# A change to a kernel

A Trainium2 kernel in raw Bass. Each change is traced through the code before it is run; then its result is given, and at the end why.

## The inputs

From the reference program:

~~~python
D_MODEL = 1024
BATCH = 1
SEQ = 256
DEPTH = 1
ROPE_THETA = 500000.0
NORM_EPS = 1e-6
BLOCK_Q = 128
MLA_HEADS = 8
MLA_NOPE_DIM = 64
MLA_ROPE_DIM = 32
MLA_QK_DIM = MLA_NOPE_DIM + MLA_ROPE_DIM
MLA_V_DIM = 64
MLA_Q_RANK = 384
MLA_KV_RANK = 256
MLA_WIDTH = MLA_HEADS * MLA_V_DIM
DIFF_HEADS = 4
DIFF_HEAD_DIM = 64
DIFF_V_DIM = 2 * DIFF_HEAD_DIM
DIFF_ROT_DIM = DIFF_HEAD_DIM // 4
DIFF_QK_WIDTH = DIFF_HEADS * 2 * DIFF_HEAD_DIM
DIFF_WIDTH = DIFF_HEADS * DIFF_V_DIM
N_BRANCHES = 2
IN_SIZES = (MLA_Q_RANK, MLA_KV_RANK, MLA_ROPE_DIM, DIFF_QK_WIDTH, DIFF_QK_WIDTH, DIFF_WIDTH, N_BRANCHES * D_MODEL)
IN_WIDTH = MLA_Q_RANK + MLA_KV_RANK + MLA_ROPE_DIM + 2 * DIFF_QK_WIDTH + DIFF_WIDTH + N_BRANCHES * D_MODEL
FFN_HIDDEN = ((-(-8 * D_MODEL // 3) + 255) // 256) * 256
GRID_W = 64
CTX_LEN = 256
D_MIX = D_MODEL
D_POOL = D_MIX // 2
POOL_WINDOWS = (2, 4, 8, 16)
POOL_GW = D_POOL // len(POOL_WINDOWS)
D_ATTN = D_MIX - D_POOL
NA_HEADS = 8
NA_KH_MAX = 8
def setup_inputs(seed=0):
    out = dict(first_inputs(seed))
    for name, value in second_inputs(seed + 1).items():
        if name != "x":
            out[name + "_2"] = value
    return out
def setup_inputs(seed=0):
    import zlib
    import numpy as np
    out = dict(_drawn_inputs(seed))
    spreads = {}
    factors = {'norm_mix_g': 2.706,
     'b_gate': 2.768,
     'mla_q_norm_g': 8.0,
     'mla_kv_norm_g': 8.0,
     'diff_lambda_k1': 8.0,
     'diff_lambda_q2': 8.0,
     'diff_subln_g': 5.108,
     'norm_ffn_g': 3.403,
     'ada_b_2': 4.395,
     'norm1_g_2': 4.705,
     'pool_scale_2': 2.796,
     'na_rpb_2': 8.0,
     'norm2_g_2': 8.6}
    for name, (base, spread) in spreads.items():
        noise = np.random.default_rng([zlib.crc32(name.encode()), seed]).standard_normal(out[name].shape)
        drawn = base * np.exp(spread * noise) if base else spread * noise
        out[name] = jnp.asarray(drawn.astype(out[name].dtype))
    for name, factor in factors.items():
        out[name] = (out[name] * factor).astype(out[name].dtype)
    return out
~~~

## The kernel

This version passes the check below. Parts that the changes do not touch are left out, as marked.

~~~python
import math
import numpy as np
import concourse.bass as bass
from concourse import mybir
from concourse.alu_op_type import AluOpType as ALU
F32 = mybir.dt.float32
F32R = mybir.dt.float32r
U32 = mybir.dt.uint32
I32 = mybir.dt.int32
BF16 = mybir.dt.bfloat16
ACT = mybir.ActivationFunctionType
AXX = mybir.AxisListType.X
P = 128
D = 1024
T = 256
NT = T // P
DC = D // P
# ... lines 18 to 39 left out
N_COLS = _at
# ... lines 41 to 43 left out
N_CONST = K_FREQ + N_FREQ
RING_SLOTS = 5
BLOCK = 1024
SLOT = 2 * BLOCK
# ... lines 48 to 50 left out
HID_BUFS = 3
ADA_FFN_BUFS, ADA_BUFS = 4, 7
SELECT_ORDER = "HDHHDHHDHHDHEDEEDEEDEEDEEDEE"
# ... lines 54 to 57 left out
OFF = dict(
    gates_T=0, dq=4096, dk=5120, dv=6144, lat=7168, qm=8512, kv=10048, km=12096, lat_hi=13632, lat_lo=14912,
    qm_T=16192, km_T=18240, dq_T=20288, dk_T=21312, o_mla=22336, o_diff=23360,
    xres=24384, xs=26432, score_bufs=26432, prob_T=28480, rope_tmp=29504, rope=30016, small=30304, posi=52288, turns=52296,
    oa_hi=7168, oa_lo=8192, ob_hi=9216, ob_lo=10240, merged=16192, merged_hi=12096, merged_lo=14144,
    c_rows=30688, ada_junk=(51520, 52344), gate_diag=4096, ada_bufs=(0, 1024, 2048, 3072, 47104, 48128, 49152),
    ctx_hi=8192, ctx_lo=10240, zx=12288, zc=16384, q_T=18432, k_T=19456, kc_T=20480, attn=21504, pooled_T=22528,
    mix_hi=0, mix_lo=2048, g1row=5120, g2row=30720, gated=18432, band=6144, pool_w=23552, shifted=28480,
# ... lines 66 to 72 stand in the diff
        self.sem, self.count, self.fixed = sem, 0, order is not None
        self.number = {key: n + 1 for n, key in enumerate(order or ())}
    def at(self, *key):
        return self.sem, self.number[key]
    def inc(self, *key):
        self.count += 1
        if self.fixed:
            assert self.number[key] == self.count, (key, self.count)
        else:
            self.number[key] = self.count
        return self.sem, 1
# ... lines 84 to 86 left out
    def wait_ge(self, sem, value):
        if value > self.passed.get(id(sem), 0):
            self.eng.wait_ge(sem, value)
            self.passed[id(sem)] = value
class Pair:
    def __init__(self, hi, lo):
        self.hi, self.lo = hi, lo
    def part(self, i, n):
        return Pair(self.hi[:, i:i + n, :], self.lo[:, i:i + n, :])
class Block:
    def __init__(self, key, src, kc, n, split):
        self.key, self.src, self.kc, self.n, self.split = key, src, kc, n, split
N_UNITS = NKEYS * NKEYS // UNIT
N_FFN = FFN // UNIT
EARLY_BESIDE_SELECT = SELECT_ORDER.count("E")
# ... lines 102 to 107 stand in the diff
V_LAG = HID_BUFS - 1
UNIT_ORDER = [v for e in range(EARLY) for v in (EARLY + e, e)] + list(range(2 * EARLY, N_UNITS))
def ring_plan(a, parked_x, parked_g2):
    plan = []
    def panel(key, w, rows, c0, n):
        step = 2 if n > UNIT else 4
        for k0 in range(0, rows // P, step):
            kc = min(step, rows // P - k0)
            src = w[k0 * P:(k0 + kc) * P, c0:c0 + n].rearrange("(c p) n -> p c n", p=P)
            plan.append(Block(key, src, kc, n, True))
    def rows_of(key, w, r0):
        for c0 in (0, 512):
            plan.append(Block(key, w[r0:r0 + 2 * P, c0:c0 + 512].rearrange("(c p) n -> p c n", p=P), 2, 512, True))
    def plain(key, src, kc, n, before=0):
        plan.insert(len(plan) - before, Block(key, src, kc, n, False))
# ... lines 123 to 162 left out
    for at in range(N_UNITS + V_LAG):
# ... lines 164 to 175 left out
def expert_matrix_order():
    n_blocks, q = 2 * EARLY_BESIDE_G, 0
    for b in range(n_blocks):
        yield "u", EARLY_BESIDE_SELECT + b // 2, b % 2
        if b == G_FROM // 2 - 1:
            yield "picks", 0, 0
        while q * (n_blocks - G_FROM) < (b + 1 - G_FROM) * N_G:
            yield "G", q, 0
            q += 1
# ... lines 185 to 187 left out
        for what, n in (("scores", i), ("exp", i - 1), ("turn", i - 2), ("values", i - 3)):
# ... lines 189 to 206 left out
def build(nc, a, out, parked_x, parked_g2, parked_units):
    from contextlib import ExitStack
    ctx = ExitStack()
    with ctx:
        sem = lambda name: ctx.enter_context(nc.semaphore(name))
        def place(name, words, dt=F32, offset=None):
            o = OFF[name] if offset is None else offset
            return nc.alloc_sbuf_tensor_at("sb_" + name, [P, words], dt, offset=SBUF_BASE + 4 * o)[:, :]
        def by_chunk(t, w=T):
            return t.rearrange("p (c t) -> p c t", t=w)
        def token_buf(name, width):
            return place(name, NT * width).rearrange("p (t d) -> p t d", t=NT)
        def pair(name, chunks_):
            hi, lo = (place(f"{name}_{w}", chunks_ * T, F32R) for w in ("hi", "lo"))
            return Pair(by_chunk(hi), by_chunk(lo))
        plan = ring_plan(a, parked_x, parked_g2)
        span = {}
        for i, b in enumerate(plan):
            span.setdefault(b.key, []).append(i)
        R = RING_SLOTS
        ring = [dict(full=place(f"slot{i}", SLOT, F32, OFF["ring"] + i * SLOT),
                     raw=place(f"raw{i}", BLOCK, F32, OFF["ring"] + i * SLOT),
                     lo=place(f"lo{i}", BLOCK, F32R, OFF["ring"] + i * SLOT),
# ... lines 230 to 232 left out
        lo_done = [sem(f"lo{s}_done") for s in range(R)]
# ... lines 234 to 246 left out
        def cut_of(i, what):
            return flat_of(i, what).rearrange("p (c n) -> p c n", c=plan[i].kc)
        def in_slot(i):
            return slot_in[i % R], 16 * (i // R + 1)
        def hi_of(i):
            return hi_done[i % R], split_no[i]
        def lo_of(i):
            return lo_done[i % R], split_no[i]
        slot_freed, release = [0] * R, {}
        def frees(i):
            s = i % R
            slot_freed[s] += 1
            release[i] = [(slot_free[s], slot_freed[s])]
            return slot_free[s], 1
        banks = [ctx.enter_context(nc.psum_tensor(f"bank{i}", [P, 512], F32)) for i in range(8)]
        bank_full = [sem(f"bank{b}_full") for b in range(8)]
        bank_free = [sem(f"bank{b}_free") for b in range(8)]
        use_of, n_used, idle_banks = {}, [0] * 8, list(range(8))
        def psum(*key):
            return banks[use_of[key][0]]
        def full(*key):
            b, n = use_of[key]
            return bank_full[b], n + 1
        def freed(*key):
            b, n = use_of[key]
            return bank_free[b], n + 1
        def fills(*key):
            return bank_full[use_of[key][0]], 1
        def gives(*key):
            return bank_free[use_of[key][0]], 1
# ... lines 277 to 279 left out
        units = [("ffn", u) for u in range(N_FFN)] + [("peer", at) for at in range(N_UNITS)]
        att_items = [("causal", i) for i in range(32)] + [("na", i) for i in range(16)]
        squared = Events(sem("squared"))
        rms_done = Events(sem("rms_done"), pairs_of(("x",)) + [("lat", 0), ("lat", 1), ("lat", 2), ("lat", 3), ("od", 0)]
                          + pairs_of(("ffn", "ctx", "mid", "mix", "peer", "end")))
        mean_done = Events(sem("mean_done"))
        scaled = [Events(sem(f"scaled{t}"), pairs_of(NORMS, 2)) for t in range(NT)]
        chunk_lo = Events(sem("chunk_lo"), pairs_of(SHIFTED, 4))
        normed = Events(sem("normed"), pairs_of(("mid", "end")))
        hi_out = Events(sem("hi_out"))
        trig = Events(sem("trig"))
        angle = Events(sem("angle"), [("sin",), ("cos",)])
        lam_step = Events(sem("lam_step"), [("dots",), ("minus",)])
        lam_exp, silu_c = Events(sem("lam_exp")), Events(sem("silu_c"))
        gate_diag = Events(sem("gate_diag"), [("g1",), ("g2",)])
        lat_scaled = Events(sem("lat_scaled"), [(t, j) for t in range(NT) for j in range(2)])
        rope_done = Events(sem("rope_done"), pairs_of(("kpe", "dq", "dk", "qm")))
        km_nope = Events(sem("km_nope"), [(t,) for t in range(NT)])
        km_pe = Events(sem("km_pe"), [(t,) for t in range(NT)])
        att_max, att_exp, att_inv = (Events(sem(n), att_items) for n in ("att_max", "att_exp", "att_inv"))
# ... lines 300 to 305 stand in the diff
        hid_gated = Events(sem("hid_gated"), units[N_FFN:])
        hid_hi = Events(sem("hid_hi"))
        hid_lo = Events(sem("hid_lo"), units)
        x5_pool, x5_dve = (Events(sem(n), [(t,) for t in range(NT)]) for n in ("x5_pool", "x5_dve"))
        best_done = Events(sem("best_done"))
        cand_done = Events(sem("cand_done"), [(h,) for h in range(PE_H)])
        places_eq = Events(sem("places_eq"))
        places_done = Events(sem("places_done"), [(h,) for h in range(PE_H - 1)])
        picked = Events(sem("picked"), [(h,) for h in range(PE_H)] + [("weight",)])
        top_exp, top_sub = Events(sem("top_exp")), Events(sem("top_sub"), [()])
        hot_eq, hot_done = Events(sem("hot_eq"), [(q,) for q in range(N_G)]), Events(sem("hot_done"), [(q,) for q in range(N_G)])
        x6_pool = Events(sem("x6_pool"), [(h,) for h in range(2)])
# ... lines 318 to 324 left out
        hid_in = [sem(f"hid{i}_in") for i in range(HID_BUFS)]
        act_self, dve_self, pool_self = (Events(sem(f"{n}_self")) for n in ("act", "dve", "pool"))
        const, cols, stat, pick_T = place("const", N_CONST), place("cols", N_COLS), place("stat", 490), place("pick_T", 3 * T)
        xres, posi = place("xres", NT * D), place("posi", NT, I32)
        n_stat = [0]
        def stat_col(n=1):
# ... lines 331 to 333 left out
            return stat[:, o:o + n]
        def col(name, c, n=1):
            o, m = COLS[name]
            assert c + n <= m
            return cols[:, o + c:o + c + n]
        ident = const[:, K_IDENT:K_IDENT + P]
        ones = const[:, K_ONES:K_ONES + P]
        iota = const[:, K_IOTA:K_IOTA + P]
        mask = const[:, K_MASK:K_MASK + 2 * P]
        freq = const[:, K_FREQ:K_FREQ + N_FREQ]
# ... lines 344 to 347 left out
        xs = token_buf("xs", D)
        half = stat_col()
        rms = {}
        for s in ("x", "lat", "od", "ffn", "ctx", "mid", "mix", "peer", "end"):
            for t in range(4 if s == "lat" else 1 if s == "od" else NT):
                n = NT * DIFF_H if s == "od" else 1
                rms[s, t] = tuple(stat_col(n) for _ in range(3))
# ... lines 355 to 360 stand in the diff
        rope_w, rope_tmp, turns = place("rope", 6 * nf), place("rope_tmp", 512), place("turns", nf, I32)
        ang, red, tmp, sin_t, cos_t, nturn = (rope_w[:, i * nf:(i + 1) * nf] for i in range(6))
        lam_s, lam_e, lam_neg, lam_junk = stat_col(2), stat_col(2), stat_col(), stat_col(DIFF_D)
        kpe = lat[:, :, Q_RANK + KV_RANK:LAT]
        dq, dk, dv = (token_buf(n, 512) for n in ("dq", "dk", "dv"))
        qm, km, kv = token_buf("qm", 768), token_buf("km", 768), token_buf("kv", 1024)
        gates_T = by_chunk(place("gates_T", 4096))
        qm_T, km_T = (by_chunk(place(n, 2048)) for n in ("qm_T", "km_T"))
        dq_T, dk_T = (by_chunk(place(n, 1024)) for n in ("dq_T", "dk_T"))
        o_mla, o_diff = token_buf("o_mla", 512), token_buf("o_diff", 512)
        oa_T, ob_T = pair("oa", 4), pair("ob", 4)
# ... lines 372 to 377 left out
        merged, merged_T = by_chunk(place("merged", 2048)), pair("merged", DC)
        c_rows, diag = place("c_rows", 2 * D), place("gate_diag", D)
        ada_bufs = [place(f"ada_w{i}", D, F32, o) for i, o in enumerate(OFF["ada_bufs"])]
        ada_junk = [place(f"ada_junk{i}", D, BF16, o) for i, o in enumerate(OFF["ada_junk"])]
        ada_at, ada_block = {}, {}
        for key, n in ADA_POINTS:
# ... lines 384 to 397 left out
        hid_raw = [by_chunk(place(f"hid{i}", 512, F32, OFF["hid"] + 1024 * i)) for i in range(HID_BUFS)]
        hid_pair = [Pair(by_chunk(place(f"hid_hi{i}", 512, F32R, OFF["hid"] + 1024 * i + 512)),
                         by_chunk(place(f"hid_lo{i}", 512, F32R, OFF["hid"] + 1024 * i))) for i in range(HID_BUFS)]
        mod = place("mod", 6 * DC)
# ... lines 402 to 432 left out
        early_buf = [place(f"early{i}", 512, F32, o) for i, o in enumerate(OFF["early"])]
# ... lines 434 to 463 left out
        def tensor_program(e):
            pe = Waits(e)
            def take(*key):
                b = idle_banks.pop(0)
                use_of[key] = (b, n_used[b])
                n_used[b] += 1
                if n_used[b] > 1:
                    pe.wait_ge(bank_free[b], n_used[b] - 1)
                return banks[b]
            def give(*key):
                idle_banks.append(use_of[key][0])
            def norm_turns(stage):
                for c2 in range(DC // 2):
                    bank = take("norm", stage, c2)
                    pe.wait_ge(const_in, 16)
                    for t in range(NT):
                        pe.wait_ge(*scaled[t].at(stage, 2 * c2 // (DC // 2)))
# ... lines 481 to 484 left out
                    ins.then_inc(*fills("norm", stage, c2))
                    give("norm", stage, c2)
            def token_panel(key, x, ready, by_token=False):
# ... lines 488 to 490 left out
                k0 = 0
                for i in span[key]:
                    hi, lo, kb = cut_of(i, "hi"), cut_of(i, "lo"), plan[i].kc
                    for tiles in ((0,), (1,)) if by_token and i == last_i else (range(NT),):
                        pe.wait_ge(*hi_of(i))
                        for t in tiles:
                            for k in range(kb):
                                pe.wait_ge(*ready[k0 + k])
                                for part in (x.hi, x.lo):
                                    e.matmul(opened[t][:, 0:n], part[:, k0 + k, t * P:(t + 1) * P], hi[:, k, :], start=i == first_i and k == 0 and part is x.hi, stop=False)
                        pe.wait_ge(*lo_of(i))
                        for t in tiles:
                            for k in range(kb):
                                ins = e.matmul(opened[t][:, 0:n], x.hi[:, k0 + k, t * P:(t + 1) * P], lo[:, k, :], start=False, stop=i == last_i and k == kb - 1)
                            if i == last_i:
                                ins.then_inc(*fills(key, t))
                    k0 += kb
                    if i < last_i:
                        ins.then_inc(*frees(i))
# ... lines 510 to 513 left out
            def feature_panel(key, x, ready):
                first_i, last_i = span[key][0], span[key][-1]
                bank = take(key)
                k0 = 0
                for i in span[key]:
                    hi, lo, kb = cut_of(i, "hi"), cut_of(i, "lo"), plan[i].kc
                    pe.wait_ge(*hi_of(i))
                    for j in range(2):
                        for k in range(kb):
                            pe.wait_ge(*ready[k0 + k])
                            for part in (x.hi, x.lo):
                                e.matmul(bank[:, j * T:(j + 1) * T], hi[:, k, j * P:(j + 1) * P], part[:, k0 + k, :],
                                         start=i == first_i and j == 0 and k == 0 and part is x.hi, stop=False, skip_group_check=True)
                    pe.wait_ge(*lo_of(i))
                    for j in range(2):
                        for k in range(kb):
                            ins = e.matmul(bank[:, j * T:(j + 1) * T], lo[:, k, j * P:(j + 1) * P], x.hi[:, k0 + k, :],
                                           start=False, stop=i == last_i and j == 1 and k == kb - 1, skip_group_check=True)
                    k0 += kb
                    if i < last_i:
                        ins.then_inc(*frees(i))
                        yield
# ... lines 536 to 541 stand in the diff
            def rows_onto(acc, key, unit, first, last):
                i0 = span[key][0]
                hid = hid_pair[unit[1] % HID_BUFS]
                pe.wait_ge(*hid_lo.at(*unit))
                parts = [((half_,), range(NT)) for half_ in range(2)] if not last else [((0, 1), (t,)) for t in range(NT)]
                for halves, tiles in parts:
                    for half_ in halves:
                        i = i0 + half_
                        hi, lo = cut_of(i, "hi"), cut_of(i, "lo")
                        pe.wait_ge(*hi_of(i))
                        for t in tiles:
                            for k in range(2):
                                for part in (hid.hi, hid.lo):
                                    e.matmul(psum(acc, 2 * half_ + t)[:, :], part[:, k, t * P:(t + 1) * P], hi[:, k, :],
                                             start=first and k == 0 and part is hid.hi, stop=False)
                        pe.wait_ge(*lo_of(i))
                        for t in tiles:
                            for k in range(2):
                                ins = e.matmul(psum(acc, 2 * half_ + t)[:, :], hid.hi[:, k, t * P:(t + 1) * P], lo[:, k, :], start=False, stop=last and k == 1)
                            if last:
                                ins.then_inc(*fills(acc, 2 * half_ + t))
                        if not last:
                            ins.then_inc(*frees(i))
# ... lines 565 to 567 left out
            def head_turns(name, src, dst_blocks, *after):
                for i0 in range(0, len(dst_blocks), 2):
                    bank = take(name, i0)
# ... lines 571 to 575 left out
                    ins.then_inc(*fills(name, i0))
# ... lines 577 to 581 left out
            for j in range(3):
                whole(token_panel(("d", j), act_T, xn))
                if j == 1:
                    for c in range(5):
                        bank = take("latT", c)
# ... lines 587 to 589 left out
                        ins.then_inc(*fills("latT", c))
# ... lines 591 to 609 left out
            for what, i in CAUSAL_ORDER:
                it = causal[min(i, N_CAUSAL - 1)]
                kc = it["n"] // P
                if what == "scores":
                    bank = take("causal", "scores", i)
# ... lines 615 to 617 left out
                    e.matmul(bank[:, 0:it["n"]], it["q"], it["k"], start=True, stop=True).then_inc(*fills("causal", "scores", i))
                    give("causal", "scores", i)
                elif what == "turn":
                    bank = take("causal", "turn", i)
# ... lines 622 to 624 left out
                    ins.then_inc(*fills("causal", "turn", i))
                    give("causal", "turn", i)
                elif what == "values":
                    bank = take("causal", "values", i)
# ... lines 629 to 637 left out
                    ins.then_inc(*fills("causal", "values", i))
# ... lines 639 to 654 left out
            def gate_row(name):
                for half_ in range(2):
                    bank = take(name, half_)
                    pe.wait_ge(*gate_diag.at(name))
                    e.matmul(bank[:, :], ones, diag[:, half_ * 512:(half_ + 1) * 512], start=True, stop=True).then_inc(*fills(name, half_))
# ... lines 660 to 688 left out
            def pooled_group(g):
                bank = take("pool", g)
# ... lines 691 to 695 left out
                ins.then_inc(*fills("pool", g))
# ... lines 697 to 700 left out
                e.matmul(bank2[:, 0:T], pool_w[:, g * P:(g + 1) * P], pooled_T[:, g, :], start=True, stop=True).then_inc(*fills("pool_w", g))
# ... lines 702 to 713 left out
            for what, i in NA_ORDER:
                h, qb, lo = i // NT, i % NT, i // NT % 2 * 64
                if what == "scores":
                    q = q_T[lo:lo + 64, h // 2, qb * P:(qb + 1) * P]
                    for part, kk in enumerate((k_T, kc_T)):
                        bank = take("na", "scores", i, part)
# ... lines 720 to 722 left out
                        e.matmul(bank[:, 0:T], q, kk[lo:lo + 64, h // 2, :], start=True, stop=True).then_inc(*fills("na", "scores", i, part))
                    for part in range(2):
                        give("na", "scores", i, part)
                elif what == "turn":
                    bank = take("na", "turn", i)
# ... lines 728 to 730 left out
                    ins.then_inc(*fills("na", "turn", i))
                    give("na", "turn", i)
                elif what == "values":
                    bank = take("na", "values", i)
# ... lines 735 to 742 left out
                    ins.then_inc(*fills("na", "values", i))
# ... lines 744 to 751 left out
            h2 = act_chunks("peer")
            take("numbers")
            def key_scores(h):
                bank = take("s", h)
# ... lines 756 to 761 left out
                ins.then_inc(*fills("s", h))
                give("s", h)
            n_h = n_e = 0
            for what in SELECT_ORDER:
                if what == "H":
                    panel = feature_panel(("wq", n_h), act_T, h2)
# ... lines 768 to 770 left out
                    whole(panel)
# ... lines 772 to 774 left out
                elif what == "E":
                    panel = feature_panel(("uT", n_e), act_T, h2)
                    next(panel)
                    if n_e == 0:
                        key_scores(PE_H - 1)
                    whole(panel)
                    n_e += 1
            early_panel = None
# ... lines 783 to 789 stand in the diff
                        bank = take("picks", t)
                        pe.wait_ge(*picked.at(PE_H - 1))
                        pe.wait_ge(*picked.at("weight"))
                        for w, src in enumerate((pick[:, 2 * t], pick[:, 2 * t + 1], weight[:, t])):
                            ins = e.transpose(bank[:, w * P:(w + 1) * P], src.rearrange("p h k -> p (h k)"), ident)
                        ins.then_inc(*fills("picks", t))
                        give("picks", t)
                else:
                    bank, h = take("G", n), hot[n % HOT_BUFS]
                    pe.wait_ge(*hot_done.at(n))
                    for j in range(TG):
                        ins = e.matmul(bank[:, j * P:(j + 1) * P], h[:, 1, j, :], h[:, 0, j, :], start=True, stop=True)
                    ins.then_inc(*fills("G", n))
                    give("G", n)
            give("numbers")
            for b in range(4):
# ... lines 806 to 812 stand in the diff
        hid_used = {}
        def scalar_program(e):
            act = Waits(e)
            done_hi = [0]
            let_go = set()
            def hi_until(key, n=None):
                end = min(span[key][-1 if n is None else n] + AHEAD, len(plan) - 1)
                while done_hi[0] <= end:
                    i = done_hi[0]
                    if i >= R and not plan[i - R].split and i - R not in let_go:
                        break
                    done_hi[0] += 1
                    if plan[i].split:
# ... lines 826 to 831 left out
            def norm_scale(stage, src, ready, xs_free):
# ... lines 833 to 852 left out
            def norm_out(stage, gain, shift=None, gain_ready=()):
                for c2 in range(DC // 2):
# ... lines 855 to 857 left out
                    bank = psum("norm", stage, c2)
# ... lines 859 to 863 left out
                    else:
# ... lines 865 to 870 left out
                        ins.then_inc(*gives("norm", stage, c2))
            def copy_out(dst, src, *key):
                act.wait_ge(*full(*key))
                e.activation(dst, src, ACT.Copy).then_inc(*gives(*key))
# ... lines 875 to 879 left out
            def pair_out(name, i0, dst):
                act.wait_ge(*full(name, i0))
                e.activation(dst.hi, by_chunk(psum(name, i0)[:, :]), ACT.Copy).then_inc(*hi_out.inc(name, i0))
            e.dma_start(xr[:, 1, :], a["x"][P:2 * P, :]).then_inc(x_in[1], 16)
            e.dma_start(cols[:, 0:N_COLS], a["cols"]).then_inc(cols_in, 16)
# ... lines 885 to 935 left out
            for what, i in CAUSAL_ORDER:
# ... lines 937 to 945 left out
                elif what == "values":
# ... lines 947 to 956 left out
                    e.activation(dst, psum("causal", "values", i)[:, it["part"]], ACT.Copy, scale=inv_of[i % 4]).then_inc(*gives("causal", "values", i))
# ... lines 958 to 979 left out
            for u in range(N_FFN + 1):
                if u < N_FFN:
                    i = u % HID_BUFS
                    hi_until(("w_gate", u))
                    if u >= HID_BUFS:
                        act.wait_ge(*hid_used["ffn", u - HID_BUFS])
                    act.wait_ge(*full(("w_gate", u)))
                    e.activation(hid_raw[i], by_chunk(psum(("w_gate", u))[:, :]), ACT.Silu).then_inc(*gives(("w_gate", u)))
                    hi_until(("w_up", u))
                    act.wait_ge(*freed(("w_up", u)))
                    e.activation(hid_pair[i].hi, hid_raw[i], ACT.Copy).then_inc(*hid_hi.inc("ffn", u))
# ... lines 991 to 1003 left out
            act.wait_ge(*full("norm", "ctx", DC // 2 - 1))
# ... lines 1005 to 1024 left out
            def beside_na():
# ... lines 1026 to 1031 left out
                for g in range(4):
# ... lines 1033 to 1035 left out
                    e.activation(act_T.hi[:, g, :], psum("pool_w", g)[:, 0:T], ACT.Copy, scale=col("pool_scale", g)).then_inc(*hi_out.inc("pool_w", g))
# ... lines 1037 to 1039 left out
            for what, i in NA_ORDER:
                h, qb, lo = i // NT, i % NT, i // NT % 2 * 64
                buf = sb_ring[i % 4]
                if what == "scores":
# ... lines 1044 to 1046 left out
                    e.activation(buf[:, T:2 * T], psum("na", "scores", i, 1)[:, 0:T], ACT.Copy, scale=NA_SCALE).then_inc(*gives("na", "scores", i, 1))
# ... lines 1048 to 1052 left out
                elif what == "turn" and i % 2 == 0:
# ... lines 1054 to 1056 left out
                elif what == "values":
                    act.wait_ge(*att_inv.at("na", i))
                    act.wait_ge(*full("na", "values", i))
                    e.activation(attn[:, qb, h * 64:(h + 1) * 64], psum("na", "values", i)[:, lo:lo + 64], ACT.Copy, scale=inv_of[i % 4]).then_inc(*gives("na", "values", i))
                elif what == "beside":
                    next(beside, None)
            for i0 in (0, 2):
                pair_out("mixa", i0, act_T.part(4 + i0, 2))
            for j in range(2):
                hi_until(("w_out2", j))
                half_squares("peer", j, (x5_pool if j == 0 else x5_dve).at(0), [full("na", "turn", N_NA - 1)])
            act.wait_ge(*ada_done.at(*ADA_STEPS[-1]))
            scale_halves("peer")
            norm_out("peer", mcol["sc2"], mcol["sh2"], [mod_done.at("sc2")])
# ... lines 1071 to 1079 stand in the diff
                if what == "H":
                    hi_until(("wq", n_h))
                    copy_out(pq_T[:, 2 * n_h:2 * n_h + 2, :], by_chunk(psum(("wq", n_h))[:, :]), ("wq", n_h))
                    copy_out(s_all[:, n_h], psum("s", n_h)[:, :].rearrange("p (g n) -> p g n", g=TW), "s", n_h)
                    n_h += 1
                elif what == "E":
                    hi_until(("uT", n_e))
# ... lines 1087 to 1093 left out
            order = list(expert_matrix_order())
            for at in range(len(order) + G_LATER):
                if at < len(order) and order[at][0] == "u":
                    hi_until(("uT", order[at][1]), order[at][2])
                elif at < len(order) and order[at][0] == "G":
                    q = order[at][1]
# ... lines 1100 to 1104 left out
                if at >= G_LATER:
                    what, n, b = order[at - G_LATER]
                    if what == "G":
                        if n == 0:
                            for b in range(3):
                                act.wait_ge(early_stored[b], 16 * len(range(b, EARLY_BESIDE_SELECT, 3)))
                            act.wait_ge(x_parked, 16)
                            act.wait_ge(g2_parked, 16)
                            act.wait_ge(*freed("picks", 1))
                        copy_out(Gv[:, :, n * TG:(n + 1) * TG], psum("G", n)[:, :].rearrange("p (t i) -> p i t", t=TG), "G", n)
                    elif b == 1:
                        early_out(n)
            for at in range(N_UNITS + V_LAG):
                if at < N_UNITS:
# ... lines 1119 to 1128 stand in the diff
                    hi_until(("v", at - V_LAG))
            x6 = cut_of(end_i, "full")
            act.wait_ge(*freed("peer_acc", 2))
            for h in range(2):
                act.wait_ge(*x6_pool.at(h))
            e.activation(end_tmp[:, 0, :], x6[:, 0, :], ACT.Square, accum_out=rms["end", 0][0]).then_inc(*squared.inc("end"))
# ... lines 1135 to 1140 left out
        x6_dve = Events(sem("x6_dve"), [(h,) for h in range(2)])
        def vector_program(e):
# ... lines 1143 to 1145 left out
            def lo_until(key, n=None, ahead=AHEAD):
                end = min(span[key][-1 if n is None else n] + ahead, len(plan) - 1)
                while done_lo[0] <= end:
# ... lines 1149 to 1152 left out
                    if plan[i].split and not lo_on_pool[i]:
                        dve.wait_ge(*hi_of(i))
                        e.tensor_tensor(flat_of(i, "lo"), flat_of(i, "raw"), flat_of(i, "hi").bitcast(F32), ALU.subtract).then_inc(lo_done[i % R], 1)
            def own(ins):
                ins.then_inc(*dve_self.inc())
                dve.wait_ge(*dve_self.at())
# ... lines 1159 to 1226 left out
            def norm_lo(stage, gain=None, dst=None):
                dst = act_T if dst is None else dst
                for c2 in range(DC // 2):
                    if gain is not None:
# ... lines 1231 to 1234 left out
                        ins.then_inc(*gives("norm", stage, c2))
                    else:
# ... lines 1237 to 1240 left out
                        e.tensor_tensor(to.lo, v, to.hi.bitcast(F32), ALU.subtract).then_inc(*chunk_lo.inc(stage, c2))
            def copy_out(dst, src, *key):
                dve.wait_ge(*full(*key))
                e.tensor_copy(dst, src).then_inc(*gives(*key))
# ... lines 1245 to 1248 left out
            def pair_lo(name, i0, dst):
                dve.wait_ge(*hi_out.at(name, i0))
                e.tensor_tensor(dst.lo, by_chunk(psum(name, i0)[:, :]), dst.hi.bitcast(F32), ALU.subtract).then_inc(*gives(name, i0))
# ... lines 1252 to 1297 left out
            for j, dst in enumerate((dq, dk, dv)):
# ... lines 1299 to 1312 left out
                if j == 1:
                    for c in range(5):
                        dve.wait_ge(*hi_out.at("latT", c))
                        g = cols[:, COLS["q_norm_g"][0] + c:COLS["q_norm_g"][0] + c + 1]
                        e.scalar_tensor_tensor(lat_T.lo[:, c, :], psum("latT", c)[:, 0:T], g, lat_T.hi[:, c, :].bitcast(F32), ALU.mult, ALU.subtract).then_inc(*gives("latT", c))
# ... lines 1318 to 1352 left out
            for what, i in CAUSAL_ORDER:
                it = causal[min(i, N_CAUSAL - 1)]
                buf = sb_ring[i % 4][:, 0:it["n"]]
                if what == "scores":
                    dve.wait_ge(*(full("causal", "turn", i - 4) if i >= 4 else full("norm", "x", DC // 2 - 1)))
                    dve.wait_ge(*full("causal", "scores", i))
                    e.scalar_tensor_tensor(buf, psum("causal", "scores", i)[:, 0:it["n"]], it["scale"], mask[:, 2 * P - it["n"]:2 * P], ALU.mult, ALU.add).then_inc(*gives("causal", "scores", i))
# ... lines 1360 to 1389 left out
            for j in range(4):
# ... lines 1391 to 1393 left out
                e.tensor_tensor(merged[:, 2 * j:2 * j + 2, :], by_chunk(psum(("b_mla", j))[:, :]), gates_T[:, 2 * j:2 * j + 2, :], ALU.mult).then_inc(*gives(("b_mla", j)))
            for i0 in (0, 2):
                pair_lo("ob", i0, ob_T.part(i0, 2))
            for j in range(4):
# ... lines 1398 to 1401 left out
                e.tensor_tensor(gb, by_chunk(psum(("b_diff", j))[:, :]), gb, ALU.mult).then_inc(*gives(("b_diff", j)))
# ... lines 1403 to 1406 left out
                e.tensor_tensor(to.lo, m, to.hi.bitcast(F32), ALU.subtract).then_inc(*merged_lo.inc(j))
            for j in range(2):
                lo_until(("w_out", j))
                for t in range(NT):
                    v = xr[:, t, 512 * j:512 * (j + 1)]
                    dve.wait_ge(*full(("w_out", j), t))
                    e.tensor_tensor(v, psum(("w_out", j), t)[:, :], v, ALU.add).then_inc(*gives(("w_out", j), t))
# ... lines 1414 to 1431 left out
            def hid_left(unit, i):
                dve.wait_ge(*hid_hi.at(*unit))
                e.tensor_tensor(hid_pair[i].lo, hid_raw[i], hid_pair[i].hi.bitcast(F32), ALU.subtract).then_inc(*hid_lo.inc(*unit))
            for u in range(N_FFN + 1):
                if u < N_FFN:
# ... lines 1437 to 1442 left out
                    e.tensor_tensor(hid_raw[i], by_chunk(psum(("w_up", u))[:, :]), hid_raw[i], ALU.mult).then_inc(*gives(("w_up", u)))
# ... lines 1444 to 1457 left out
            for half_ in range(2):
                for t in range(NT):
                    v = xr[:, t, half_ * 512:(half_ + 1) * 512]
                    dve.wait_ge(*full("ffn_acc", 2 * half_ + t))
                    e.tensor_tensor(v, psum("ffn_acc", 2 * half_ + t)[:, :], v, ALU.add).then_inc(*gives("ffn_acc", 2 * half_ + t))
            def ctx_copy(j):
                copy_out(zc[:, 1, 512 * (j - 2):512 * (j - 1)], psum(("ctx_in2", j), 1)[:, :], ("ctx_in2", j), 1)
            def final_norm(stage, xv, junk, gain_i):
# ... lines 1466 to 1470 left out
                for t in range(NT):
                    dve.wait_ge(*rms_done.at(stage, t))
                    e.scalar_tensor_tensor(xv[:, t, :], xv[:, t, :], rms[stage, t][2], cut_of(gain_i, "full")[:, 0, :], ALU.mult, ALU.mult).then_inc(*normed.inc(stage, t))
# ... lines 1474 to 1478 left out
            dve.wait_ge(*full("norm", "ctx", DC // 2 - 1))
# ... lines 1480 to 1505 left out
            def beside_na():
# ... lines 1507 to 1515 left out
                for g in range(4):
# ... lines 1517 to 1519 left out
                    e.scalar_tensor_tensor(act_T.lo[:, g, :], psum("pool_w", g)[:, 0:T], col("pool_scale", g), act_T.hi[:, g, :].bitcast(F32), ALU.mult, ALU.subtract).then_inc(*gives("pool_w", g))
# ... lines 1521 to 1525 left out
            for what, i in NA_ORDER:
                h, qb = i // NT, i % NT
                buf = sb_ring[i % 4]
                if what == "scores":
# ... lines 1530 to 1535 left out
                    e.scalar_tensor_tensor(buf[:, 0:T], psum("na", "scores", i, 0)[:, 0:T], NA_SCALE, cut_of(blk, "full")[:, 0, o:o + T], ALU.mult, ALU.add).then_inc(*gives("na", "scores", i, 0))
# ... lines 1537 to 1553 left out
            for j in range(2):
                lo_until(("w_out2", j))
                c = slice(512 * j, 512 * (j + 1))
                for t in range(NT):
# ... lines 1558 to 1563 left out
                    e.tensor_tensor(g, psum(("w_out2", j), t)[:, :], g1row[:, c], ALU.mult).then_inc(*gives(("w_out2", j), t))
# ... lines 1565 to 1589 left out
            iota_p, whole = numbers[:, 0:P], numbers[:, P:P + 3].bitcast(U32)
# ... lines 1591 to 1595 left out
            ins.then_inc(*fills("numbers"))
# ... lines 1597 to 1623 left out
            for what in SELECT_ORDER:
# ... lines 1625 to 1627 left out
                elif what == "E":
                    lo_until(("uT", n_e))
                    n_e += 1
                else:
# ... lines 1632 to 1636 left out
                    if h >= 1:
                        best_pairs(h - 1)
                        if h == PE_H:
                            own(e.tensor_copy(best, topv[:, :, 0]))
                            e.tensor_tensor(topv, topv, best.unsqueeze(2).to_broadcast([P, NT * PE_H, TOPK]), ALU.subtract).then_inc(*top_sub.inc())
                        match_places(h - 1)
                    n_d += 1
            sum_places(PE_H - 1)
            dve.wait_ge(*top_exp.at())
            own(e.tensor_reduce(total16, topv, AXX, ALU.add))
# ... lines 1647 to 1653 stand in the diff
                    for t in range(NT):
# ... lines 1655 to 1661 stand in the diff
                    toks = slice(n * TG, (n + 1) * TG)
                    e.tensor_tensor(h, iota_p.unsqueeze(1).unsqueeze(1).to_broadcast([P, 2, TG, P]),
                                    pT[:, 0:2, toks].unsqueeze(3).to_broadcast([P, 2, TG, P]), ALU.is_equal).then_inc(*hot_eq.inc(n))
            e.tensor_copy(best[:, 0:1], iota_p[:, 0:1]).then_inc(*gives("numbers"))
            n_loaded = [0] * HID_BUFS
            for at in range(N_UNITS + V_LAG):
                if at < N_UNITS:
# ... lines 1669 to 1675 stand in the diff
                    dve.wait_ge(*freed("G", N_G - 1))
                    e.tensor_tensor(hid_raw[i], hid_raw[i], Gv[:, 2 * u:2 * u + 2, :], ALU.mult).then_inc(*hid_gated.inc("peer", at))
                    hid_left(("peer", at), i)
                if at >= V_LAG:
                    lo_until(("v", at - V_LAG))
            x6, g2 = cut_of(end_i, "full"), cut_of(end_g2_i, "full")
            dve.wait_ge(*in_slot(end_g2_i))
            dve.wait_ge(*in_slot(end_i))
            for t in range(NT):
                for half_ in range(2):
# ... lines 1686 to 1688 left out
                    e.tensor_tensor(g, psum("peer_acc", n)[:, :], g2[:, 0, c], ALU.mult).then_inc(*gives("peer_acc", n))
# ... lines 1690 to 1703 left out
            for t in range(NT):
                dve.wait_ge(*rms_done.at("end", t))
                e.scalar_tensor_tensor(x6[:, t, :], x6[:, t, :], rms["end", t][2], cut_of(end_g_i, "full")[:, 0, :], ALU.mult, ALU.mult).then_inc(*normed.inc("end", t))
        def pool_program(e):
# ... lines 1708 to 1710 left out
            def lo_until(key, n=None):
                end = min(span[key][-1 if n is None else n] + AHEAD, len(plan) - 1)
                while done_lo[0] <= end:
# ... lines 1714 to 1717 left out
                    if plan[i].split and lo_on_pool[i]:
                        pool.wait_ge(*hi_of(i))
                        e.tensor_tensor(flat_of(i, "lo"), flat_of(i, "raw"), flat_of(i, "hi").bitcast(F32), ALU.subtract).then_inc(lo_done[i % R], 1)
# ... lines 1721 to 1870 left out
        def sync_program(e):
# ... lines 1872 to 1892 left out
            e.dma_start(const, a["const"]).then_inc(const_in, 16)
# ... lines 1894 to 1918 left out
            for at in range(N_UNITS + V_LAG):
# ... lines 1920 to 1924 left out
                if at + 1 < N_UNITS and UNIT_ORDER[at + 1] < EARLY:
                    i, u = (at + 1) % HID_BUFS, UNIT_ORDER[at + 1]
                    sp.wait_ge(*(hid_used["peer", at + 1 - HID_BUFS] if at + 1 >= HID_BUFS else full("G", N_G - 1)))
                    b, nth = early_slot(u)
                    sp.wait_ge(early_stored[b], 16 * (nth + 1))
                    e.dma_start(hid_raw[i], parked_units[u].rearrange("p (c t) -> p c t", t=T)).then_inc(hid_in[i], 16)
# ... lines 1931 to 1946 left out
def pooling_band():
    t = np.arange(T)
    band = np.zeros((T, 4, T), np.float64)
    for g, w in enumerate(POOL_WINDOWS):
        lo, hi = np.clip(t - w // 2, 0, T), np.clip(t + w // 2, 0, T)
# ... lines 1952 to 1966 left out
def kernel(**inputs):
# ... lines 1968 to 1994 left out
    parked_x = nc.dram_tensor("parked_x", (T, D), F32, kind="Internal").ap()
    parked_g2 = nc.dram_tensor("parked_g2", (P, D), F32, kind="Internal").ap()
# ... lines 1997 to 2000 left out
~~~

## The check

Each version is built for the chip and then run in the instruction-level simulator with its race detector on. The run must end, and the outputs must be finite and agree with the reference within bounds. A version can fail by a data race, a semaphore race, a deadlock, NaN or inf, wrong values, a read of memory that it has not written, or a refusal by the build. The simulator fills memory that was never written with NaN and refuses most reads of bytes that still belong to an earlier tile.

## Change 1, to the kernel above

~~~diff
--- before.py
+++ after.py
@@ -66,7 +66,7 @@
     s=0, cand=4096, pq_T=8192, eq=12288, s_work=14336, cand_work=14848, v12=18432, i12=18944, i12f=19456, abf=19968, keys_T=20480,
     topv=15360, topi=15616, ab=15872, pick=16384, weight=16896,
     early=(22528, 23040, 23552, 52288),
-    G=0, act_hi=32768, act_lo=34816, ring=36864, hid=36864 + 5 * 2048, const=50176, cols=50840, mod=50968, stat=51024, pick_T=51520,
+    G=0, act_hi=32768, act_lo=34816, ring=36864, hid=36864 + 5 * 2048, const=50176, cols=50840, mod=50968, stat=51024, pick_T=51520, addend=52800,
 )
 class Events:
     def __init__(self, sem, order=None):
@@ -102,6 +102,7 @@
 EARLY = EARLY_BESIDE_SELECT + EARLY_BESIDE_G
 HOT_BUFS = 3
 G_LATER = 5
+SUM_LATER = 4
 TG = 4
 N_G = T // TG
 G_FROM = 4
@@ -300,6 +301,9 @@
         od_mixed = Events(sem("od_mixed"), [(h, qb) for h in range(DIFF_H) for qb in range(NT)])
         od_scaled = Events(sem("od_scaled"), [(t, h) for t in range(NT) for h in range(DIFF_H)])
         gate_open = Events(sem("gate_open"))
+        beside_G = [u for what, u, b in expert_matrix_order() if what == "u" and b == 1]
+        unit_summed = Events(sem("unit_summed"), [(u, j) for u in beside_G for j in range(2)])
+        unit_gelu = Events(sem("unit_gelu"), [(u,) for u in UNIT_ORDER if u >= EARLY])
         merged_sum, merged_lo = (Events(sem(n), [(j,) for j in range(4)]) for n in ("merged_sum", "merged_lo"))
         ada_done = Events(sem("ada_done"), ADA_STEPS)
         mod_done = Events(sem("mod_done"), [(n,) for n in ("csh1", "csc1", "sh1", "sc1", "sh2", "sc2")])
@@ -355,6 +359,8 @@
         first_half = {(s, t): stat_col() for s in ("ffn", "peer", "end") for t in range(NT)}
         shifted = place("shifted", 1024)
         act_T = pair("act", DC)
+        act_both = place("act_both", 2 * DC * T, F32R, OFF["act_hi"]).rearrange("p (w c t) -> p c w t", w=2, c=DC)
+        addend = place("addend", T)
         lat, lat_T = token_buf("lat", LAT), pair("lat", 5)
         posf = stat_col(NT)
         nf = NT * N_FREQ
@@ -536,6 +542,33 @@
                 ins.then_inc(*fills(key))
                 release[last_i] = [full(key)]
                 give(key)
+            def unit_panel(u, ready):
+                key = ("uT", u)
+                bank = [take(key, j) for j in range(2)]
+                k0 = 0
+                for i in span[key]:
+                    hi, lo, kb = cut_of(i, "hi"), cut_of(i, "lo"), plan[i].kc
+                    first, last = i == span[key][0], i == span[key][-1]
+                    pe.wait_ge(*hi_of(i))
+                    for j in range(2):
+                        for k in range(kb):
+                            pe.wait_ge(*ready[k0 + k])
+                            e.matmul(bank[j][:, :].rearrange("p (w t) -> p w t", w=2), hi[:, k, j * P:(j + 1) * P], act_both[:, k0 + k],
+                                     start=first and k == 0, stop=False, skip_group_check=True)
+                    pe.wait_ge(*lo_of(i))
+                    for j in range(2):
+                        for k in range(kb):
+                            ins = e.matmul(bank[j][:, 0:T], lo[:, k, j * P:(j + 1) * P], act_T.hi[:, k0 + k, :],
+                                           start=False, stop=last and k == kb - 1, skip_group_check=True)
+                        if last:
+                            ins.then_inc(*fills(key, j))
+                    k0 += kb
+                    if not last:
+                        ins.then_inc(*frees(i))
+                        yield
+                release[span[key][-1]] = [full(key, 1)]
+                for j in range(2):
+                    give(key, j)
             def whole(steps):
                 for _ in steps:
                     pass
@@ -783,7 +816,7 @@
             for what, n, b in expert_matrix_order():
                 if what == "u":
                     if b == 0:
-                        early_panel = feature_panel(("uT", n), act_T, h2)
+                        early_panel = unit_panel(n, h2)
                     next(early_panel, None)
                 elif what == "picks":
                     for t in range(NT):
@@ -806,7 +839,7 @@
                 take("peer_acc", b)
             for at in range(N_UNITS + V_LAG):
                 if at < N_UNITS and UNIT_ORDER[at] >= EARLY:
-                    whole(feature_panel(("uT", UNIT_ORDER[at]), act_T, h2))
+                    whole(unit_panel(UNIT_ORDER[at], h2))
                 if at >= V_LAG:
                     v = at - V_LAG
                     rows_onto("peer_acc", ("v", v), ("peer", v), v == 0, v == N_UNITS - 1)
@@ -1071,9 +1104,16 @@
             def early_out(u):
                 b, nth = early_slot(u)
                 act.wait_ge(early_stored[b], 16 * nth)
-                act.wait_ge(*full(("uT", u)))
-                e.activation(by_chunk(early_buf[b]), by_chunk(psum(("uT", u))[:, :]), ACT.Gelu).then_inc(*gives(("uT", u)))
-                act.wait_ge(*freed(("uT", u)))
+                if u < EARLY_BESIDE_SELECT:
+                    act.wait_ge(*full(("uT", u)))
+                    e.activation(by_chunk(early_buf[b]), by_chunk(psum(("uT", u))[:, :]), ACT.Gelu).then_inc(*gives(("uT", u)))
+                    act.wait_ge(*freed(("uT", u)))
+                else:
+                    for j in range(2):
+                        act.wait_ge(*unit_summed.at(u, j))
+                        e.activation(early_buf[b][:, j * T:(j + 1) * T], psum(("uT", u), j)[:, 0:T], ACT.Gelu).then_inc(*gives(("uT", u), j))
+                    for j in range(2):
+                        act.wait_ge(*freed(("uT", u), j))
                 e.dma_start(parked_units[u], early_buf[b]).then_inc(early_stored[b], 16)
             n_h = n_e = n_d = 0
             for what in SELECT_ORDER:
@@ -1119,10 +1159,9 @@
                     i, u = at % HID_BUFS, UNIT_ORDER[at]
                     if u >= EARLY:
                         hi_until(("uT", u))
-                        if at >= HID_BUFS:
-                            act.wait_ge(*hid_used["peer", at - HID_BUFS])
-                        act.wait_ge(*full(("uT", u)))
-                        e.activation(hid_raw[i], by_chunk(psum(("uT", u))[:, :]), ACT.Gelu).then_inc(*gives(("uT", u)))
+                        for j in range(2):
+                            act.wait_ge(*freed(("uT", u), j))
+                        e.activation(hid_raw[i], hid_raw[i], ACT.Gelu).then_inc(*unit_gelu.inc(u))
                     act.wait_ge(*hid_gated.at("peer", at))
                     e.activation(hid_pair[i].hi, hid_raw[i], ACT.Copy).then_inc(*hid_hi.inc("peer", at))
                 if at >= V_LAG:
@@ -1647,7 +1686,17 @@
             own(e.reciprocal(inv16, total16))
             e.tensor_tensor(weight.rearrange("p t h k -> p h t k"), topv.rearrange("p (h t) k -> p h t k", t=NT),
                             inv16.rearrange("p (h t) -> p h t", t=NT).unsqueeze(3).to_broadcast([P, PE_H, NT, TOPK]), ALU.mult).then_inc(*picked.inc("weight"))
-            for what, n, b in expert_matrix_order():
+            def sum_halves(u):
+                for j in range(2):
+                    bank = psum(("uT", u), j)
+                    dve.wait_ge(*full(("uT", u), j))
+                    own(e.tensor_copy(addend, bank[:, T:2 * T]))
+                    e.tensor_tensor(bank[:, 0:T], bank[:, 0:T], addend, ALU.add).then_inc(*unit_summed.inc(u, j))
+                    dve.wait_ge(*unit_summed.at(u, j))
+            order = list(expert_matrix_order())
+            for at, (what, n, b) in enumerate(order + [("", 0, 0)] * SUM_LATER):
+                if at >= SUM_LATER and order[at - SUM_LATER][0] == "u" and order[at - SUM_LATER][2] == 1:
+                    sum_halves(order[at - SUM_LATER][1])
                 if what == "u":
                     lo_until(("uT", n), b, 1)
                 elif what == "picks":
@@ -1655,7 +1704,7 @@
                         copy_out(pT[:, :, t * P:(t + 1) * P], psum("picks", t)[:, 0:3 * P].rearrange("p (w t) -> p w t", w=3), "picks", t)
                     for t in range(NT):
                         dve.wait_ge(*freed("picks", t))
-                else:
+                elif what == "G":
                     h = hot[n % HOT_BUFS]
                     if n >= HOT_BUFS:
                         dve.wait_ge(*full("G", n - HOT_BUFS))
@@ -1669,7 +1718,14 @@
                     i, u = at % HID_BUFS, UNIT_ORDER[at]
                     if u >= EARLY:
                         lo_until(("uT", u))
-                        dve.wait_ge(*freed(("uT", u)))
+                        if at >= HID_BUFS:
+                            dve.wait_ge(*hid_used["peer", at - HID_BUFS])
+                        for j in range(2):
+                            bank, h = psum(("uT", u), j), hid_raw[i][:, j, :]
+                            dve.wait_ge(*full(("uT", u), j))
+                            own(e.tensor_copy(h, bank[:, T:2 * T]))
+                            e.tensor_tensor(h, bank[:, 0:T], h, ALU.add).then_inc(*gives(("uT", u), j))
+                        dve.wait_ge(*unit_gelu.at(u))
                     else:
                         n_loaded[i] += 1
                         dve.wait_ge(hid_in[i], 16 * n_loaded[i])
~~~

### Trace

**Step 1. Hunks in order.**
- `OFF` gains `addend=52800`; `SUM_LATER = 4` is new.
- `beside_G`, `unit_summed` (keys (u, j)) and `unit_gelu` (keys (u,)) add event lists and two semaphores.
- `act_both` is a second view over act_hi/act_lo; `addend` has 256 words.
- `unit_panel` takes two PSUM banks per unit, one per j, and replaces `feature_panel` for units beside G and in the expert loop.
- `early_out` branches: later units are read per j after `unit_summed`.
- ACT's expert loop drops its `hid_used` wait and applies Gelu in place on `hid_raw`.
- DVE gains `sum_halves`, delayed by four items, and `else` becomes `elif what == "G"`.
- DVE's expert loop fills `hid_raw` from two banks, then waits on `unit_gelu`.

**Step 2. Is `act_both` the right bytes?** act_hi is 8·256 = 2048 words at 32768, so it ends at 34816, exactly where act_lo starts. "p (w c t) -> p c w t" indexed by k gives [128, 2, 256]: w=0 is hi, w=1 is lo. That is 512 moving columns into one 2 KiB bank, which is the limit for one matmul. The dtype is F32R, as in `pair`. `ready[k0 + k]` is the wait under which the old panel read both parts. Names and writers agree.

**Step 3. Does accumulation hold?** For each j the bank is separate. With two blocks per unit, `start=first and k == 0` is true once per bank and covers all 512 columns. Later hi matmuls accumulate, and the lo matmuls add only to 0:T. The left half is hi·x.hi + lo·x.hi and the right half is hi·x.lo; their sum is the old result. The Trainium skill says the start flag clears bits in its own bank only, so j=1's start cannot harm j=0.

**Step 4. Keys and counts.** `take(key, j)` stores `(("uT", u), j)`, and `full(("uT", u), j)`, `psum` and `gives` use the same tuple. Each bank gets one `fills`, on its last lo matmul, and one `gives`. `release` uses `full(key, 1)`; j=1 is last, and matmuls complete in program order. Nothing is double counted.

**Step 5. Space.** addend ends at word 53056, or 212224 bytes past the base. Early buffer 3 ends at 52288+512 = 52800, so it only touches. pick_T ends at 52288. ada_junk1 is 1024 bf16 = 512 words, 52344 to 52856, so 56 words overlap addend. The total from base zero is under about 208 KiB; with a 16384-byte base it is 228608 against 229376. SBUF_BASE itself stands in an omitted line; both natural values leave several hundred bytes. The ada overlap is in time past: ACT waits `ada_done.at(*ADA_STEPS[-1])` before the peer norm, and DVE's first addend write follows `full(("uT", u), 0)`, whose weights come through ACT's later hi work.

**Step 6. `sum_halves` operands and order.** The copy is PSUM to SBUF in fp32 and `own` waits for it. The add has one PSUM input and one SBUF input, with a 4-byte PSUM output, which is legal for VectorE. `dve.wait_ge(*unit_summed.at(u, j))` precedes the next overwrite of addend. ACT reads j=0 after `unit_summed.at(u, 0)` while DVE moves to j=1 in another bank, so those accesses do not collide. ACT gives the bank, after which PE may retake it; DVE's accesses precede that through `unit_summed`. `beside_G` lists units in the DVE loop's order, so the fixed-order assertion holds.

**Step 7. Can two banks per unit starve or deadlock the G phase?** One bank is held by numbers, leaving seven, A to G. Taking about four G items per block as an example, the order is u0b0, u0b1, picks, u1b0, u1b1, u2b0 (indices 0 to 5), G0–G3 (6–9), u2b1 (10), G4–G7 (11–14), u3b0 (15).

u0 takes A,B; picks C,D; u1 E,F; u2 G,A. Reuse of A at PE index 5 needs ACT to free u0 at loop trip 1+5 = 6, which needs DVE's sum at trip 1+4 = 5. DVE trip 5 needs PE index 1 for its sum, and its `lo_until` needs early blocks. ACT's trip-6 G work includes omitted lines, so nothing is claimed for them beyond the printed waits.

G0 takes B and G3 takes E, freed at ACT trip 9; G5 takes B again, freed at 11. u3 at index 15 takes E (freed at 14) and G (u2 j0, sum at DVE 14, Gelu at ACT 15). So PE index p needs ACT trip p or, once, p+1.

DVE trip p needs PE p−4 for sums and `full("G", n - HOT_BUFS)` for hot buffers, both behind p. Dependencies go backwards; no cycle appears. Fewer G items per block shift the indices but again lead to about trip p.

**Step 8. Tail.** Four padding items ("", 0, 0) run the last sums and match no other branch, which is why `elif` is needed. After `give("numbers")` the PE takes four accumulators, leaving four banks, or two units of two. Numbers is freed by DVE after its loop, and the last sums need no later PE work.

**Step 9. Expert loop: who guards `hid_raw`?** ACT lost its `hid_used` wait, and DVE now has it before its first write. At at=0 (u=EARLY) there is no such wait; the sync line using `full("G", N_G-1)` suggests that hot buffers share this memory. DVE writes after `full(("uT", u), 0)`, issued by PE after all G matmuls, and matmuls complete in order, so those reads are over.

At at=3, DVE waits for `hid_used["peer", 0]`, meaning PE's rows for v=0 in PE trip 2. That needs `hid_lo` of unit 0 and v work done by trip 2, so it does not wait on DVE trip 3. ACT's write of `hid_pair[i].hi` follows `hid_gated`, hence DVE's `hid_used` wait. For early units the DMA's wait still stands.

**Step 10. The in-place handoff.** DVE copies the right half to h, `own` waits, the add gives bank j. ACT waits `freed` for both j, runs Gelu on `hid_raw`, and increments `unit_gelu`. DVE waits `unit_gelu.at(u)` before multiplying by Gv. ACT's increments follow UNIT_ORDER without early units, the list's order. PE retakes a bank two units later, after DVE's give. At the last trips PE only runs `rows_onto`, and no new wait lacks an increment.

**Step 11. `early_out`.** Units below EARLY_BESIDE_SELECT keep the one-bank path and `feature_panel`; the others use `unit_panel`, so keys match. Two Gelu writes fill the halves, and ACT waits for both `freed` before the DMA. The earlier store is awaited through `early_stored[b]`.

**Step 12. Weighing.** Every followed suspicion closed. The riskiest new access is DVE's write of `hid_raw` where ACT's guard was removed; `dve.wait_ge(*hid_used["peer", at - HID_BUFS])` closes it, with `full(("uT", u), j)` for the first trips. Residual doubt lies in omitted GpSimd and ACT lines that might use the old `("uT", u)` key, and in the base offset. The forecast is a pass.

Verdict before the run: it passes the check (chance of passing: 83 in 100).

### Result

The version read memory that it had not written, or went out of bounds.

~~~text
RuntimeError: Attempt to read data for sbuf tensor sb_act_both_80 (id: 37) accessed memory that's potentially conflicting with
  - sb_act_hi_78 (line 215, 
~~~

## Trying a fix

The message, cut after "line 215,", refuses a read of `sb_act_both_80` because it may conflict with `sb_act_hi_78`. `pair("act", DC)` allocates act_hi at word 32768 and act_lo at 34816, 2048 words each. The norms write through `act_T.hi` and `act_T.lo`. The change calls `place("act_both", ...)`, a third allocation over the same 4096 words, which nothing writes; `unit_panel` then reads `act_both[:, k0 + k]`. The addresses agree, as step 2 found, but the bytes still belong to the tensors that wrote them. A repair has to let writers and readers share one allocation. Making `act_T` two slices of it keeps every writer and the 512-column matmul. The other new reads, of `addend`, `hid_raw` and `early_buf`, use the tensor that was written.

~~~diff
--- before.py
+++ after.py
@@ -359,6 +359,7 @@
         first_half = {(s, t): stat_col() for s in ("ffn", "peer", "end") for t in range(NT)}
         shifted = place("shifted", 1024)
-        act_T = pair("act", DC)
-        act_both = place("act_both", 2 * DC * T, F32R, OFF["act_hi"]).rearrange("p (w c t) -> p c w t", w=2, c=DC)
+        act_words = place("act", 2 * DC * T, F32R, OFF["act_hi"])
+        act_T = Pair(by_chunk(act_words[:, 0:DC * T]), by_chunk(act_words[:, DC * T:2 * DC * T]))
+        act_both = act_words.rearrange("p (w c t) -> p c w t", w=2, c=DC)
         addend = place("addend", T)
         lat, lat_T = token_buf("lat", LAT), pair("lat", 5)
~~~

The norm writes and all panel reads now name one allocation, so the refused read meets its own tensor's bytes. Offsets, sizes and dtype stay the same, and `part` and `bitcast` work on slices as before. The space total does not grow. The remaining risk is a fault that the early stop hid, in the bank rotation beside G or in the `hid_raw` handoff, or a left-out line that relies on separate act tensors. A pass is likely. Chance of passing: 77 in 100.

The patched version passed the check.

The run confirms that one allocation for writers and readers removes the refusal, and that no second fault showed in the simulator; the patched version was not run on a chip. The patch only quiets the check: the instructions, addresses, waits and order stay the same, and nothing of the change is given up. That the norms write through `act_T` rests partly on left-out lines. Bank rotation and the `hid_raw` handoff passed together, neither tested alone.

## Why change 1 failed

The check's text decides: the simulator "refuses most reads of bytes that still belong to an earlier tile". Matching offsets do not transfer ownership. Before the change, `feature_panel` took `part` from `(x.hi, x.lo)`, the views that `pair` had made and the writers used, so writer and reader named one tensor. On a chip, the same addresses would give the written hi and lo words under the same `ready` waits (not run).

On a chip. Only the checker objects to this; by the code and the pages no harm to the result on a chip follows (not run).

The trace in hindsight. Step 2 went wrong. It concluded "Names and writers agree", but it compared addresses, sizes and dtype, not the tensors that the names stand for. `place` shows the difference: each call runs `nc.alloc_sbuf_tensor_at("sb_" + name, ...)`, a new tensor. Step 1 had already called `act_both` "a second view", which it is not.

Step 5 leaves SBUF_BASE open, as it says itself; its word arithmetic holds, and the patched version, with the same total, was built. Step 7's claim that no cycle appears rests on a sample spacing of four G items, not on the constants; the passing run ended without a deadlock, which bears out the conclusion for this version, not the sample. Step 9 is wrong about at=3. `UNIT_ORDER` puts the early unit 1 there, so DVE takes the `hid_in` branch and has no `hid_used` wait; its first one is at at=4, for `hid_used["peer", 1]`, whose rows PE issues in its trip 3. That wait too looks back to an earlier trip, so the step's conclusion stands. Step 12 ranked `hid_raw` as the riskiest access and passed over the first read of a new allocation. The patched version keeps the other hunks.

To carry over. When a change lays a new allocation over live bytes to read them in another shape, check under which tensor they were written: here a view of one allocation passes and a second allocation at the same offset is refused, though the addresses match.
